# A change to a kernel

A Trainium2 kernel in Tile for eight cores. Each change is traced through the code before it is run; then its result is given, and at the end why.

## The inputs

From the reference program:

~~~python
D_MODEL = 1024
BATCH = 1
SEQ = 1024
DEPTH = 1
GRID_W = 64
CTX_LEN = 256
RET_HEADS = 4
RET_DK = D_MODEL // RET_HEADS
RET_DV = 2 * RET_DK
RET_CHUNK = 128
DIFF_DH = 64
DIFF_HEADS = D_MODEL // (2 * DIFF_DH)
DIFF_BLOCK = 128
D_FF = ((8 * D_MODEL // 3 + 127) // 128) * 128
CONV_W = 3
ROPE_BASE = 10000.0
LN_EPS = 1e-5
RET_Q = RET_HEADS * RET_DK
RET_V = RET_HEADS * RET_DV
DIFF_QK = DIFF_HEADS * 2 * DIFF_DH
DIFF_V = DIFF_HEADS * 2 * DIFF_DH
IN_SIZES = (RET_Q, RET_Q, RET_V, RET_V, DIFF_QK, DIFF_QK, DIFF_V, D_MODEL, D_MODEL)
N_IN = 2 * RET_Q + 2 * RET_V + 2 * DIFF_QK + DIFF_V + 2 * D_MODEL
kernel_name = 'hybrid_retention_diffattn_dit_layer'
_drawn_inputs = setup_float32
def setup_float32(seed: int = 0) -> dict:
    key = jax.random.key(0)
    ks = jax.random.split(key, 24)
    L, D = DEPTH, D_MODEL
    beta = (8.0 * DEPTH) ** -0.25
    def nrm(k, shape, scale):
        return scale * jax.random.normal(k, shape, jnp.float32)
    gamma0 = 1.0 - 2.0 ** (-5.0 - np.arange(RET_HEADS, dtype=np.float32))
    logit0 = jnp.asarray(np.log(gamma0 / (1.0 - gamma0)), jnp.float32)
    return {
        'x': nrm(ks[0], (BATCH, SEQ, D), 1.0),
        'c': nrm(ks[1], (BATCH, D), 1.0),
        'ctx': nrm(ks[2], (BATCH, CTX_LEN, D), 1.0),
        'c_ctx': nrm(ks[3], (D,), 1.0),
        'ln_in_g': 1.0 + nrm(ks[4], (D,), 0.02),
        'ln_in_b': nrm(ks[5], (D,), 0.02),
        'w_mod': nrm(ks[6], (L, D, 6 * D), 0.5 * D ** -0.5),
        'b_mod': nrm(ks[7], (L, 6 * D), 0.02),
        'w_in': nrm(ks[8], (L, D, N_IN), D ** -0.5),
        'b_gate': nrm(ks[9], (L, 2 * D), 0.02),
        'ret_decay_logit': logit0 + nrm(ks[10], (L, 2, RET_HEADS), 0.1),
        'diff_lambda': nrm(ks[11], (L, 4, DIFF_DH), 0.1),
        'diff_subln_g': 1.0 + nrm(ks[12], (L, 2 * DIFF_DH), 0.02),
        'w_ret_out': nrm(ks[13], (L, RET_V, D), RET_V ** -0.5),
        'w_diff_out': nrm(ks[14], (L, DIFF_V, D), DIFF_V ** -0.5),
        'w_o': nrm(ks[15], (L, D, D), beta * D ** -0.5),
        'ln1_g': 1.0 + nrm(ks[16], (L, D), 0.02),
        'ln1_b': nrm(ks[17], (L, D), 0.02),
        'w_up': nrm(ks[18], (L, D, 2 * D_FF), D ** -0.5),
        'conv_w': nrm(ks[19], (L, CONV_W, D_FF), CONV_W ** -0.5),
        'conv_b': nrm(ks[20], (L, D_FF), 0.02),
        'w_down': nrm(ks[21], (L, D_FF, D), beta * D_FF ** -0.5),
        'ln2_g': 1.0 + nrm(ks[22], (L, D), 0.02),
        'ln2_b': nrm(ks[23], (L, D), 0.02),
    }
def setup_float32(seed=0):
    import zlib
    import numpy as np
    out = dict(_drawn_inputs(seed))
    spreads = {}
    factors = {'ctx': 4.415,
     'c_ctx': 3.025,
     'ln_in_g': 2.85,
     'b_mod': 4.496,
     'b_gate': 49.618,
     'ret_decay_logit': 26.12,
     'diff_lambda': 8.0,
     'diff_subln_g': 64.0,
     'ln1_g': 7.673,
     'ln1_b': 7.745,
     'conv_b': 24.853,
     'ln2_g': 7.934,
     'ln2_b': 8.21,
     'ln_in_b': 5.235}
    for name, (base, spread) in spreads.items():
        noise = np.random.default_rng([zlib.crc32(name.encode()), seed]).standard_normal(out[name].shape)
        drawn = base * np.exp(spread * noise) if base else spread * noise
        out[name] = jnp.asarray(drawn.astype(out[name].dtype))
    for name, factor in factors.items():
        out[name] = (out[name] * factor).astype(out[name].dtype)
    return out
def setup_inputs():
    return {k: jnp.asarray(v).astype(jnp.bfloat16) for k, v in setup_float32(0).items()}
~~~

## The kernel

This version passes the check below. Parts that the changes do not touch are left out, as marked.

~~~python
import numpy as np
import ml_dtypes
from contextlib import ExitStack
import concourse.bass as bass
from concourse import mybir
BF = mybir.dt.bfloat16
F32 = mybir.dt.float32
F32R = mybir.dt.float32r
F16 = mybir.dt.float16
AF = mybir.ActivationFunctionType
OP = mybir.AluOpType
AX = mybir.AxisListType.X
EPS = 1e-5
ALPHA = 2.0 ** 0.25
GROUP = [list(range(8))]
OFF_QR, OFF_KR, OFF_VR, OFF_GR = 0, 1024, 2048, 4096
OFF_QD, OFF_KD, OFF_VD, OFF_GATE = 6144, 7168, 8192, 9216
NFF = 22
NW = 8
NW2 = 8
C_COSR, C_SINR = 0, 1024
C_WV = 2048
C_QF, C_QB = 2052, 2308
C_DP, C_DN = 2564, 3076
C_END = 3588
def input_shard_spec():
    m = ("core_a", "core_b", "hbm")
    return {"x": (None, m, None), "ctx": (None, m, None)}
def _axial(head_dim):
    half = head_dim // 2
    inv = (10000.0 ** (-(np.arange(0, half, 2, dtype=np.float32) / half))).astype(np.float32)
    row = np.repeat(np.arange(16, dtype=np.float32), 64)
    col = np.tile(np.arange(64, dtype=np.float32), 16)
    return np.concatenate([row[:, None] * inv, col[:, None] * inv], axis=-1)
# ... lines 35 to 50 left out
def _table_d():
    ad = np.tile(_axial(64).T, (4, 1))
    return np.concatenate([np.cos(ad), np.sin(ad)], axis=1).astype(np.float16)
def _table_i():
    t = np.zeros((128, 256), np.float32)
    t[:, 0:128] = np.eye(128)
    for p in range(128):
        if p % 64 < 32:
            t[p + 32, 128 + p] = -1.0
        else:
            t[p - 32, 128 + p] = 1.0
    return t
def kernel(tc, ins, outs):
    nc = tc.nc
    out = outs[0]
    V, S, G, T, SP = nc.vector, nc.scalar, nc.gpsimd, nc.tensor, nc.sync
# ... lines 67 to 79 left out
    with ExitStack() as es:
# ... lines 81 to 83 left out
        def B(name, dt=F32):
            return pp.tile([128, 512 if dt == F32 else 1024], dt, name=name, tag="B", bufs=8)
        def W(name, dt=BF):
            return wp.tile([128, 4096 if dt in (BF, F16) else 2048], dt, name=name, tag="W")
        def const(shape, dt, name):
            return cp.tile(shape, dt, name=name)
        def kv(ap, k=8):
            return ap.rearrange("p (k n) -> p k n", k=k)
        def rows(ap):
            return ap.rearrange("(n f) -> n f", f=128)
        def sync(a, b):
            tc.add_manual_dep(a.ins, b.ins.name, mybir.DependencyInfo(mybir.DependencyClass.Sync, mybir.DependencyReason.DATA), reason="pace")
        def after(a, b):
            tc.add_manual_dep(a.ins, b.ins.name, mybir.DependencyInfo(mybir.DependencyClass.NoSync, mybir.DependencyReason.DATA), reason="order")
        chain, gate = [], []
        def ld(o_, i_, depth=2):
            d = SP.dma_start(out=o_, in_=i_)
            if len(chain) >= depth:
                sync(d, chain[-depth])
            elif gate:
                sync(d, gate[0])
            chain.append(d)
            return d
# ... lines 107 to 110 left out
        def at(shape, dt, name):
            return ap_.tile(shape, dt, name=name)
        def et(shape, dt, name):
            return ep.tile(shape, dt, name=name)
        xo = W("xo")
        xown, cown = xo[:, 0:1024], xo[0:32, 1024:2048]
        SP.dma_start(out=xown, in_=x)
        SP.dma_start(out=cown, in_=ctx)
        vecA = const([16, 128], BF, "vecA")
        S.dma_start(out=vecA[0:8, :], in_=rows(ins["c"][0]))
        S.dma_start(out=vecA[8:16, :], in_=rows(ins["c_ctx"][:]))
        lg = const([128, 2], BF, "lg")
        S.dma_start(out=lg[:], in_=ins["ret_decay_logit"][0][:, bass.ds(hd, 1)].rearrange("a b -> b a").partition_broadcast(128).rearrange("p b a -> p (b a)"))
        wm1 = kv(xo[:, 2048:4096])
        SP.dma_start(out=wm1, in_=w_mod[:, :, bass.ds(pid * 256, 256)])
        identf = ep.tile([128, 256], F32, name="identf", tag="pt", bufs=10)
        SP.dma_start(out=identf[:], in_=tab_i[:, :])
        vec1 = const([80, 128], BF, "vec1")
        pos1, r = {}, 0
        for nm, ap, n in [("lig", ins["ln_in_g"][:], 8),
                          ("lib", ins["ln_in_b"][:], 8), ("bmod", ins["b_mod"][0], 48),
                          ("l1g", ins["ln1_g"][0], 8), ("l1b", ins["ln1_b"][0], 8)]:
            S.dma_start(out=vec1[r:r + n, :], in_=rows(ap))
            pos1[nm] = (r, r + n)
            r += n
        wqk = W("wqk", F16)
        wqkd = kv(wqk[:, 0:2048].bitcast(BF))
        SP.dma_start(out=wqkd[:, :, 128:256], in_=w_in[:, :, bass.ds(pid * 128 + OFF_KD, 128)])
        SP.dma_start(out=wqkd[:, :, 0:128], in_=w_in[:, :, bass.ds(pid * 128 + OFF_QD, 128)])
        tabd = wqk[:, 2048:4096]
        SP.dma_start(out=tabd, in_=tab_d[:, :])
        ident = const([128, 128], BF, "ident")
        ident16 = const([128, 128], F16, "ident16")
# ... lines 144 to 148 left out
        xT16 = const([128, 8, 160], F16, "xT16")
        HK = [(0, 3), (3, 6), (6, 8)]
        hxt = []
        for i, (a, b) in enumerate(HK):
            w = W("hx%d" % i, F16)
            hxt.append(w[:, 0:8 * (b - a) * 160].rearrange("p (r f) -> p r f", r=8))
        mhalf = const([128, 16], F32, "mhalf")
        G.memset(mhalf[:], -0.5)
        def rsqrt(dst, src, n, scale=None, np_=128):
            tmp = const([128, n], F32, "rs_" + dst.name)
            if scale is None:
                G.tensor_scalar(out=tmp[0:np_, :], in0=src, scalar1=EPS, scalar2=None, op0=OP.add)
            else:
                G.tensor_scalar(out=tmp[0:np_, :], in0=src, scalar1=scale, scalar2=EPS, op0=OP.mult, op1=OP.add)
            return G.tensor_tensor(out=dst[0:np_, :], in0=tmp[0:np_, :], in1=mhalf[0:np_, 0:n], op=OP.pow)
        mv = const([128, 2, 2], F32, "mv")
        G.memset(mv[:], 1.0)
        rs0 = const([128, 2], F32, "rs0")
        xrow = const([128, 1024], F16, "xrow")
        crow = ep.tile([32, 1024], F16, name="crow", tag="pt", bufs=10)
        srcs = [(xown, 128), (cown, 32)]
        for a, (src, np_) in enumerate(srcs):
            st = const([128, 2, 6], F32, "st%d" % a)
            for i in range(2):
                V.bn_stats(st[0:np_, i, :], src[:, i * 512:(i + 1) * 512])
            aggr = V.bn_aggr(mv[0:np_, a, :], st[0:np_].rearrange("p a b -> p (a b)"))
        after(V.tensor_copy(ident[:], identf[:, 0:128]), aggr)
        after(V.tensor_copy(ident16[:], identf[:, 0:128]), aggr)
# ... lines 177 to 179 left out
        S.copy(rotf[:], identf[:, 128:256])
        for a, (src, np_) in enumerate(srcs):
            xri = V.tensor_scalar(out=(xrow, crow)[a][:], in0=src, scalar1=mv[0:np_, a, 0:1], scalar2=rs0[0:np_, a:a + 1], op0=OP.subtract, op1=OP.mult)
        colA = const([128, 16], F32, "colA")
        ps = B("colps", BF)
        colT = T.transpose(ps[:, 0:16], vecA[:], ident[0:16, 0:16])
        V.tensor_copy(colA[:], ps[:, 0:16])
        cth = const([128, 16], F32, "cth")
        S.activation(cth[:], colA[:], AF.Tanh, scale=0.5)
        ch = const([128, 16], F32, "ch")
        V.tensor_scalar(out=ch[:], in0=colA[:], scalar1=0.5, scalar2=None, op0=OP.mult)
        condf = const([128, 16], F32, "condf")
        condi = V.scalar_tensor_tensor(out=condf[:], in0=cth[:], scalar=1.0, in1=ch[:], op0=OP.add, op1=OP.mult)
        after(condi, xri)
        cond = const([128, 8, 4], BF, "cond")
        V.tensor_copy(cond[:, :, 0:2].rearrange("p k s -> p s k"), condf[:].rearrange("p (s k) -> p s k", s=2))
        V.tensor_tensor(out=cond[:, :, 2:4].rearrange("p k s -> p s k"), in0=condf[:].rearrange("p (s k) -> p s k", s=2),
                        in1=cond[:, :, 0:2].rearrange("p k s -> p s k"), op=OP.subtract)
        ps = B("modps")
# ... lines 199 to 222 left out
        V.tensor_scalar(out=la[:], in0=lgf[:], scalar1=-1.0, scalar2=None, op0=OP.mult)
        V.tensor_tensor(out=lb_[:], in0=lgf[:], in1=la[:], op=OP.min)
        S.activation(le[:], lb_[:], AF.Exp)
        S.activation(ll[:], le[:], AF.Ln, bias=1.0)
        V.tensor_scalar(out=lm[:], in0=lgf[:], scalar1=0.0, scalar2=None, op0=OP.min)
        V.tensor_tensor(out=ld_[:], in0=lm[:], in1=ll[:], op=OP.subtract)
        col1 = const([128, 80], F32, "col1")
        ps = B("colps", BF)
        T.transpose(ps[:, 0:80], vec1[:], ident[0:80, 0:80])
        V.tensor_copy(col1[:], ps[:, 0:80])
        def c1(nm):
            return col1[:, pos1[nm][0]:pos1[nm][1]]
        hT = at([128, 8, 1024], BF, "hT")
# ... lines 236 to 239 left out
        GB = const([128, 2, 2, 8], F32, "GB")
        mdone = []
        cc0 = tc.collective(replica_groups=GROUP, shared_outs=[mod1r[:]] + hxt, sems=4)
        with cc0 as cc:
            incs = []
            for i, (a, b) in enumerate(HK):
                incs.append(cc.remote_dma_broadcast_einops(hxt[i], xT16[:, a:b, :].rearrange("p k t -> p (k t)"), remote_sem=cc.sems[i], repeat="R p f -> S p R f"))
                if i == 0:
                    incm = cc.remote_dma_broadcast_einops(mod1r[:], mod1[:], remote_sem=cc.sems[3], repeat="R p f -> S p R f")
            cc.wait_inc(cc.sems[3], incm, acquire=[mod1r[:]])
            m1 = mod1r[:].rearrange("p r (b s) -> p s (r b)", s=2)
            for s in range(2):
# ... lines 252 to 259 left out
            for i, (a, b) in enumerate(HK):
                cc.wait_inc(cc.sems[i], incs[i], acquire=[hxt[i]])
                hv = hxt[i].rearrange("p r (k t) -> p r k t", t=160)
                for k in range(a, b):
# ... lines 264 to 280 left out
        for nm, ap, n in [("bg", ins["b_gate"][0], 16), ("cb", ins["conv_b"][0], 22),
                          ("cw0", ins["conv_w"][0][0], 22), ("cw1", ins["conv_w"][0][1], 22),
                          ("cw2", ins["conv_w"][0][2], 22), ("sub", ins["diff_subln_g"][0], 1)]:
# ... lines 284 to 287 left out
        SP.dma_start(out=dl[:], in_=ins["diff_lambda"][0].partition_broadcast(128))
# ... lines 289 to 293 left out
        tabr = ep.tile([128, 1024], BF, name="tabr", tag="pt", bufs=10)
        tabm = ep.tile([128, 1024], BF, name="tabm", tag="pt", bufs=10)
        SP.dma_start(out=tabr[:, 0:516], in_=tab_r[:, C_WV:C_DP])
        SP.dma_start(out=tabm[:], in_=tab_r[:, C_DP:C_END])
# ... lines 298 to 308 left out
        def hx(k, h):
            return hT[:, k, h * 512:(h + 1) * 512]
        def hc(k):
            return hcT[:, k, :]
        def htok(k, tt):
            return hT[:, k, tt * 128:(tt + 1) * 128] if tt < 8 else hcT[:, k, (tt - 8) * 128:(tt - 7) * 128]
        late = []
        vaug = et([128, 10, 129], BF, "vaug")
# ... lines 317 to 322 left out
        late.append(G.memset(vaug[:, :, 128:129], 1.0))
        vr = at([128, 10, 256], BF, "vr")
        qT = at([128, 2, 1024], BF, "qT")
        kT = at([128, 2, 1280], BF, "kT")
        nmx = at([128, 2, 8, 3], F32, "nmx")
        Mz = et([128, 8, 128], BF, "Mz")
        late.append(G.memset(Mz[:], 0.0))
        for l_ in late:
            after(l_, hownl)
        oA = at([128, 8, 128], BF, "oA")
        yA = at([128, 8, 256], BF, "yA")
        sgA = at([128, 8, 256], BF, "sgA")
        oR = const([128, 8, 128], BF, "oR")
        wdif, wret, wo = [], [], []
        for lst, src, n, nm in [(wdif, w_dif, 2, "wdif"), (wret, w_ret, 4, "wret")]:
            for i in range(n):
                w = W("%s%d" % (nm, i))
                ld(w[:].rearrange("p (k n) -> p k n", k=4), src[:, i * 4:(i + 1) * 4, :])
                lst.append(w)
        ysR = W("ysR")
        V.memset(ysR[:, 0:1], 0.0)
        yR = ysR[:, 0:2048].rearrange("p (r f) -> p r f", r=8)
        sgR = ysR[:, 2048:4096].rearrange("p (r f) -> p r f", r=8)
        grp = [(1, 0), (1, 1), (0, 0), (0, 1)]
        qkps = [B("qdps%d" % i) for i in range(4)]
        kcps = B("kcps")
        def qk_mm(i, k):
            which, h = grp[i]
            T.matmul(qkps[i][:], wqkd[:, k, which * 128:(which + 1) * 128], hx(k, h), start=(k == 0), stop=(k == 7))
        rlast_ = []
        def rope_mul(i):
            which, h = grp[i]
            ab = []
            for o in range(2):
                t = tp.tile([128, 512], F32R, name="ropeab", tag="rf", bufs=4)
                V.tensor_tensor(out=t[:], in0=qkps[i][:], in1=tabd[:, o * 1024 + h * 512:o * 1024 + h * 512 + 512], op=OP.mult)
                ab.append(t)
            return ab
        def rope_dif(i, ab):
            which, h = grp[i]
            dstt = (qaug, kaug)[which]
            sl = slice(h * 512, h * 512 + 512)
            ps2 = B("rotps")
            T.matmul(ps2[:], identr[:], ab[0][:], start=True, stop=False)
            T.matmul(ps2[:], rotf[:], ab[1][:], start=False, stop=True)
            for c in range(2):
                pr = slice(c * 64, c * 64 + 64)
                rlast_.append(S.copy(dstt[c][pr, sl], ps2[pr, :]))
# ... lines 371 to 386 left out
        queue = []
        def pull(t):
            while queue and t > 0:
                c, f = queue.pop(0)
                f()
                t -= c
        def u_v(tt):
            ps = B("vps")
            for k in range(8):
                T.matmul(ps[:, 0:384], htok(k, tt), wvv[:, k, :], start=(k == 0), stop=(k == 7))
            S.copy(vaug[:, tt, 0:128], ps[:, 0:128])
            S.copy(vr[:, tt, :], ps[:, 128:384])
        tg = const([128, 16, 128], BF, "tg")
        bgh = const([128, 16], F32, "bgh")
        def u_tg(ct):
            ps = B("gtps")
            wv_ = wgate[ct // 4]
            for k in range(8):
                T.matmul(ps[:, 0:128], wv_[:, k, (ct % 4) * 128:(ct % 4 + 1) * 128], hown[:, k, :], start=(k == 0), stop=(k == 7))
            S.activation(tg[:, ct, :], ps[:, 0:128], AF.Tanh, scale=0.5, bias=bgh[:, ct:ct + 1])
        def u_gr(tt):
            ps = B("gps")
            for k in range(8):
                T.matmul(ps[:, 0:256], htok(k, tt), wgv[:, k, :], start=(k == 0), stop=(k == 7))
            th = tp.tile([128, 256], BF, name="th")
            S.activation(th[:], ps[:, 0:256], AF.Tanh, scale=0.5)
            V.scalar_tensor_tensor(out=sgA[:, tt, :], in0=th[:], scalar=1.0, in1=ps[:, 0:256], op0=OP.add, op1=OP.mult)
        rraw = {}
        def u_qr(which, h, j):
# ... lines 416 to 420 left out
            raw = tp.tile([128, 512], BF, name="rraw%d" % j, tag="rt", bufs=6)
            V.tensor_scalar(out=raw[:], in0=ps[:], scalar1=scl, scalar2=None, op0=OP.mult)
            rraw[j] = raw
            if j == 1:
                cos = tabc[:, C_COSR + h * 512:C_COSR + h * 512 + 512]
                sin = tabc[:, C_SINR + h * 512:C_SINR + h * 512 + 512]
                for j in range(2):
                    e = V if j == 0 else G
                    t1 = tp.tile([128, 512], BF, name="rt1%d" % j, tag="rt", bufs=6)
                    t2 = tp.tile([128, 512], BF, name="rt2%d" % j, tag="rt", bufs=6)
# ... lines 431 to 433 left out
        def u_kc(j):
            ps = B("kcps2")
            for k in range(8):
                T.matmul(ps[:, 0:256], wrv[:, k, 256 + j * 128:256 + (j + 1) * 128], hc(k), start=(k == 0), stop=(k == 7))
            S.activation(kT[:, j, 1024:1280], ps[:, 0:256], AF.Copy, scale=1.0 / 16)
        knat = at([128, 10, 256], BF, "knat")
        def u_kn(tt):
            ps = B("knps", BF)
            for j in range(2):
                T.transpose(ps[:, j * 128:(j + 1) * 128], kT[:, j, tt * 128:(tt + 1) * 128], ident[:])
            V.tensor_copy(knat[:, tt, :], ps[:, 0:256])
# ... lines 445 to 452 left out
        col2 = const([128, 105], F32, "col2")
        def c2(nm):
            return col2[:, pos2[nm][0]:pos2[nm][1]]
        lq = const([128, 2, 64], F32, "lq")
# ... lines 457 to 464 left out
        def small_params():
            ps = B("colps", BF)
            T.transpose(ps[:, 0:105], vec2[:], ident[0:105, 0:105])
            V.tensor_copy(col2[:], ps[:, 0:105])
            V.tensor_scalar(out=bgh[:], in0=c2("bg"), scalar1=0.5, scalar2=None, op0=OP.mult)
            after(V.tensor_tensor(out=lq[:], in0=dl[:, 0:4:2, :], in1=dl[:, 1:4:2, :], op=OP.mult), mdone[-1])
            V.tensor_reduce(ls[:], lq[:], axis=AX, op=OP.add)
            S.activation(lex[:], ls[:], AF.Exp)
            V.tensor_tensor(out=nlam[:], in0=lex[:, 1:2], in1=lex[:, 0:1], op=OP.subtract)
            V.tensor_scalar(out=nlam[:], in0=nlam[:], scalar1=-0.2, scalar2=None, op0=OP.add)
            V.tensor_scalar(out=sub8[:], in0=c2("sub"), scalar1=0.8, scalar2=None, op0=OP.mult)
        def decays():
            rlast = rlast_[-1]
            for s in range(2):
                after(S.activation(wvd[:, s * 2:s * 2 + 2], tabr[:, s * 2:s * 2 + 2], AF.Exp, scale=ld_[:, s:s + 1]), rlast)
                after(S.activation(qdec[:, s, :], tabr[:, 4 + s * 256:4 + (s + 1) * 256], AF.Exp, scale=ld_[:, s:s + 1]), rlast)
            after(S.activation(gC[:], ld_[:], AF.Exp, scale=256.0), rlast)
            mk1 = tp.tile([128, 512], BF, name="mk1", tag="rt", bufs=6)
            mk2 = tp.tile([128, 512], BF, name="mk2", tag="rt", bufs=6)
            after(S.activation(mk1[:], tabm[:, 0:512], AF.Exp, scale=ld_[:, 0:1]), rlast)
            after(S.activation(mk2[:], tabm[:, 512:1024], AF.Exp, scale=ld_[:, 1:2]), rlast)
            after(V.tensor_tensor(out=mk[:], in0=mk1[:], in1=mk2[:], op=OP.mult), mdone[-1])
            for r_ in range(2):
                d_ = mk[:, r_ * 384:r_ * 384 + 128]
                after(V.tensor_tensor(out=d_, in0=d_, in1=ident[:], op=OP.add), mdone[-1])
        def mx_unit(qt):
            for j in range(2):
                pss = []
                for c in range(2):
                    pr = slice(c * 64, c * 64 + 64)
                    ps = B("mxps")
                    T.matmul(ps[:], qaug[c][pr, qt * 128:(qt + 1) * 128], kaug[c][pr, j * 512:(j + 1) * 512], start=True, stop=True)
                    pss.append(ps)
                for c in range(2):
                    V.tensor_reduce(nmx[:, c, qt, j:j + 1], pss[c][:], axis=AX, op=OP.max, negate=True)
        def mx_ctx(q0):
            pss = []
            for c in range(2):
                ps = B("mxps")
                pss.append(ps)
            for j in range(2):
                for c in range(2):
                    pr = slice(c * 64, c * 64 + 64)
                    T.matmul(pss[c][:, j * 256:(j + 1) * 256], qaug[c][pr, (q0 + j) * 128:(q0 + j + 1) * 128], kaug[c][pr, 1024:1280], start=True, stop=True)
            for c in range(2):
                V.tensor_reduce(nmx[:, c, q0:q0 + 2, 2:3], pss[c][:].rearrange("p (a b) -> p a b", a=2), axis=AX, op=OP.max, negate=True)
        def mx_fin(half):
            hs = slice(half * 4, half * 4 + 4)
            for c, colp in [(0, 64), (1, 0)]:
                V.tensor_reduce(Mz[:, hs, colp:colp + 1], nmx[:, c, hs, :], axis=AX, op=OP.min)
            pull(1.0)
            ps = B("mzps", BF)
            for j in range(4):
                T.transpose(ps[:, j * 128:(j + 1) * 128], Mz[:, half * 4 + j, :], ident[:])
            sl = slice(half * 512, half * 512 + 512)
            V.tensor_copy(qaug[0][64:65, sl], ps[64:65, 0:512])
            V.tensor_copy(qaug[1][0:1, sl], ps[0:1, 0:512])
        ssq = at([128, 8], F32, "ssq")
        P = {}
        def sc_unit(half, kt):
            sl = slice(half * 512, half * 512 + 512)
            pt = ep.tile([128, 2, 512], BF, name="pt", tag="pt", bufs=10)
            for c in range(2):
                ps = B("scps")
                T.matmul(ps[:], kaug[c][:, kt * 128:(kt + 1) * 128], qaug[c][:, sl], start=True, stop=True)
                S.activation(pt[:, c, :], ps[:], AF.Exp, scale=0.125)
            P[half, kt] = pt
        osb = {}
        def pv_unit(half, j):
            qt = half * 4 + j
            if j == 0:
                osb[half] = tp.tile([128, 4, 128], F32, name="osb", bufs=1)
            ob = osb[half]
            ps = B("pvps")
            pv = ps[:].rearrange("p (c f) -> p c f", c=2)
            for c in range(2):
                for kt in range(10):
                    T.matmul(pv[:, c, 0:129], P[half, kt][:, c, j * 128:(j + 1) * 128], vaug[:, kt, :], start=(kt == 0), stop=(kt == 9))
            rc = tp.tile([128, 2], F32, name="rc")
            V.reciprocal(rc[:], pv[:, :, 128])
            rl = tp.tile([128, 1], F32, name="rl")
            V.tensor_tensor(out=rl[:], in0=rc[:, 1:2], in1=nlam[:], op=OP.mult)
            o1 = tp.tile([128, 128], F32, name="o1")
            V.tensor_scalar(out=o1[:], in0=pv[:, 1, 0:128], scalar1=rl[:], scalar2=None, op0=OP.mult)
            V.scalar_tensor_tensor(out=ob[:, j, :], in0=pv[:, 0, 0:128], scalar=rc[:, 0:1], in1=o1[:], op0=OP.mult, op1=OP.add)
            sq = tp.tile([128, 128], BF, name="sq")
            S.activation(sq[:], ob[:, j, :], AF.Square, accum_out=ssq[:, qt:qt + 1])
        rss = {}
        def o_rs(half):
            rss[half] = const([128, 4], F32, "rso%d" % half)
            rsqrt(rss[half], ssq[:, half * 4:half * 4 + 4], 4, scale=1.0 / 128)
        def o_fin(half):
            rs = rss[half]
            ps = B("otps", BF)
            for j in range(4):
                on = tp.tile([128, 128], BF, name="on")
                V.tensor_scalar(out=on[:], in0=osb[half][:, j, :], scalar1=rs[:, j:j + 1], scalar2=None, op0=OP.mult)
                T.transpose(ps[:, j * 128:(j + 1) * 128], on[:], ident[:])
            V.tensor_scalar(out=oA[:, half * 4:half * 4 + 4, :].rearrange("p a b -> p (a b)"), in0=ps[:, 0:512], scalar1=sub8[:], scalar2=None, op0=OP.mult)
        Sb = [[None] * 4 for _ in range(2)]
        S32 = [tp.tile([128, 512], F32, name="S32_%d" % s, tag="rf", bufs=4) for s in range(2)]
        def st_unit(i, s):
# ... lines 567 to 570 left out
            for r_ in range(2):
                vt = tp.tile([128, 256], BF, name="vt%d" % r_)
                V.tensor_scalar(out=vt[:], in0=vr[:, chunk * 2 + r_, :], scalar1=wvd[:, s * 2 + r_:s * 2 + r_ + 1], scalar2=None, op0=OP.mult)
                vts.append(vt)
            for j in range(2):
                for r_ in range(2):
                    T.matmul(ps[:, j * 256:(j + 1) * 256], knat[:, chunk * 2 + r_, j * 128:(j + 1) * 128], vts[r_][:], start=(r_ == 0), stop=(r_ == 1))
            if i == 0:
                V.tensor_copy(S32[s][:], ps[:])
            else:
                V.scalar_tensor_tensor(out=S32[s][:], in0=S32[s][:], scalar=gC[:, s:s + 1], in1=ps[:], op0=OP.mult, op1=OP.add)
            sb = at([128, 512], BF, "Sb%d_%d" % (s, tgt))
            S.copy(sb[:], S32[s][:])
            Sb[s][tgt] = sb
        ams, qfs = {}, {}
        def am_unit(n):
            ps = B("aps")
            for kt in range(2):
                for j in range(2):
                    T.matmul(ps[:, kt * 256:(kt + 1) * 256], kT[:, j, n * 256 + kt * 128:n * 256 + (kt + 1) * 128], qT[:, j, n * 256:(n + 1) * 256], start=(j == 0), stop=(j == 1))
            am = tp.tile([128, 512], BF, name="am", bufs=2)
            V.tensor_tensor(out=am[:], in0=ps[:], in1=mk[:], op=OP.mult)
            qf = tp.tile([128, 2, 2, 256], BF, name="qf", bufs=2)
            for s_ in range(2):
                for j in range(2):
                    V.tensor_tensor(out=qf[:, s_, j, :], in0=qT[:, j, n * 256:(n + 1) * 256], in1=qdec[:, s_, :], op=OP.mult)
            ams[n], qfs[n] = am, qf
        def y_unit(n):
            am, qf = ams[n], qfs[n]
            py = B("yps")
            for r_ in range(2):
                o = py[:, r_ * 256:(r_ + 1) * 256]
                for kt in range(2):
                    T.matmul(o, am[:, kt * 256 + r_ * 128:kt * 256 + (r_ + 1) * 128], vr[:, n * 2 + kt, :], start=(kt == 0), stop=False)
                for s in range(2):
                    for j in range(2):
                        T.matmul(o, qf[:, s, j, r_ * 128:(r_ + 1) * 128], Sb[s][n][:, j * 256:(j + 1) * 256], start=False, stop=(s == 1 and j == 1))
            S.copy(yA[:, n * 2:n * 2 + 2, :].rearrange("p a b -> p (a b)"), py[:])
        mm = const([128, 32], F32, "mm")
        growt = [const([128, 1024], BF, "grow%d" % i) for i in range(2)]
        ones = const([128, 128], BF, "ones")
        late.append(V.memset(ones[:], 1.0))
        after(late[-1], mdone[-1])
        def u_mm():
            m2 = mod2r[:].rearrange("p r b -> p (r b)")
            V.tensor_tensor(out=mm[:], in0=m2, in1=bm[:, 16:48], op=OP.add)
        def u_grow(gi, half):
            lo, sc_ = ((0, 0.5), (24, 1.0))[gi]
            ps = B("growps")
            dgs = []
            for j in range(4):
                dg = tp.tile([128, 128], BF, name="dg", bufs=2)
                V.tensor_scalar(out=dg[:], in0=ident[:], scalar1=mm[:, lo + half * 4 + j:lo + half * 4 + j + 1], scalar2=sc_, op0=OP.mult, op1=OP.mult)
                dgs.append(dg)
            for j in range(4):
                T.matmul(ps[:, j * 128:(j + 1) * 128], ones[:], dgs[j][:], start=True, stop=True)
            S.copy(growt[gi][:, half * 512:(half + 1) * 512], ps[:])
        small_params()
        for qt in range(4):
            mx_unit(qt)
            pull(1.6)
        for q0 in range(0, 4, 2):
            mx_ctx(q0)
            pull(1.0)
        mx_fin(0)
        ps = B("mod2ps")
        for b in range(4):
            for k in range(8):
                T.matmul(ps[:, b * 4:b * 4 + 4], wm2v[:, k, b * 128:(b + 1) * 128], cond[:, k, :], start=(k == 0), stop=(k == 7))
        V.tensor_reduce(mod2[:], ps[:, 0:16].rearrange("p (b h s) -> p b s h", b=4, h=2)[:, :, 0, :], axis=AX, op=OP.add)
        with tc.collective(replica_groups=GROUP, shared_outs=[mod2r[:]], sems=1) as cc:
            inc = cc.remote_dma_broadcast_einops(mod2r[:], mod2[:], remote_sem=cc.sems[0], repeat="R p f -> S p R f")
            cc.wait_inc(cc.sems[0], inc, acquire=[mod2r[:]])
        queue += tg_units
        for kt in range(10):
            sc_unit(0, kt)
            if kt % 2 == 1 and kt < 8:
                mx_unit(4 + kt // 2)
            pull(0.8)
        mx_ctx(4)
        mx_ctx(6)
        pull(1.0)
        mx_fin(1)
        for j in range(4):
            pv_unit(0, j)
            pull(1.0)
        pull(20)
        u_mm()
        queue += qr_units
        o_rs(0)
        decays()
        for kt in range(10):
            sc_unit(1, kt)
            pull(1.8)
            if kt == 2:
                o_fin(0)
            if kt >= 6:
                u_grow((kt - 6) // 2, kt % 2)
        pull(100)
        queue += gr_units[:4]
        for tt in (8, 9):
# ... lines 672 to 676 left out
        for j in range(4):
            pv_unit(1, j)
            if j < 3:
                st_unit(j + 1, 0)
                pull(0.3)
                st_unit(j + 1, 1)
        o_rs(1)
        am_unit(0)
        pull(2.0)
        am_unit(1)
        pull(2.0)
        o_fin(1)
        with tc.collective(replica_groups=GROUP, shared_outs=[oR[:], ysR[:]], sems=3, stream="a2a") as cc:
            i1 = cc.remote_dma_broadcast_einops(oR[:], oA[:], remote_sem=cc.sems[0], rearrange="R p S f -> S p R f")
            y_unit(0)
            am_unit(2)
            y_unit(1)
            am_unit(3)
            y_unit(2)
            y_unit(3)
            queue += gr_units[4:]
            i3 = cc.remote_dma_broadcast_einops(yR, yA[:], remote_sem=cc.sems[2], rearrange="R p S f -> S p R f")
            pull(100)
            i2 = cc.remote_dma_broadcast_einops(sgR, sgA[:], remote_sem=cc.sems[1], rearrange="R p S f -> S p R f")
            cc.wait_inc(cc.sems[0], i1, acquire=[oR[:]])
            dummy = const([128, 1], BF, "dummy")
            gate2 = G.tensor_copy(dummy[:], oR[:, 0, 0:1])
            cc.wait_inc(cc.sems[2], i3, acquire=[yR])
            cc.wait_inc(cc.sems[1], i2, acquire=[sgR])
        sEarly.close()
        wp2 = es.enter_context(tc.sbuf_pool(name="wring2", bufs=1, reuse_waits="tile"))
        tk = es.enter_context(tc.sbuf_pool(name="tok", bufs=1, reuse_waits="tile"))
        order = ["E0", "E1", "E2", "E3", "E4", "E5", "E6"] + (["E7"] if NW2 == 8 else []) + ["W"] * 7 + ["E0", "E1", "W", "E2", "E3", "E4", "E5", "E6"]
        def W2(name):
            t = order.pop(0)
            if t == "W":
                return wp.tile([128, 4096], BF, name=name, tag="W")
            return wp2.tile([128, 4096], BF, name=name, tag=t)
        for i in range(2):
            w = W2("wo%d" % i)
            ld(w[:].rearrange("p (k n) -> p k n", k=4), w_o[:, i * 4:(i + 1) * 4, :])
            wo.append(w)
        def tt_(shape, dt, name, bufs=1):
            return tk.tile(shape, dt, name=name, bufs=bufs)
        def upload(base, name):
            res = []
            for i in range(6):
                n = 512 if i < 5 else 256
                w = W2(name + str(i))
                wv_ = w[:, 0:8 * n].rearrange("p (k n) -> p k n", k=8)
                if name == "wupg" and i == 2:
                    gate[:] = [gate2]
                    chain.clear()
                ld(wv_, w_up[:, :, base + i * 512:base + i * 512 + n])
                res.append(wv_)
            return res
        wgt = upload(2816, "wupg")
        rowt = {}
        for nm in ["ln_in_g", "ln_in_b", "ln1_g", "ln1_b", "ln2_g", "ln2_b"]:
            ap = ins[nm][:] if nm.startswith("ln_in") else ins[nm][0]
            rowt[nm] = tt_([128, 1024], BF, "row_" + nm)
            sync(SP.dma_start(out=rowt[nm][:], in_=ap.partition_broadcast(128)), gate2)
        GB2 = const([128, 2, 8], F32, "GB2")
        sc2 = const([128, 8], F32, "sc2c")
        V.tensor_scalar(out=sc2[:], in0=mm[:, 16:24], scalar1=1.0, scalar2=None, op0=OP.add)
        V.tensor_tensor(out=GB2[:, 0, :], in0=c1("l1g"), in1=sc2[:], op=OP.mult)
        tb3 = const([128, 8], F32, "tb3")
        V.tensor_tensor(out=tb3[:], in0=c1("l1b"), in1=sc2[:], op=OP.mult)
        V.tensor_tensor(out=GB2[:, 1, :], in0=tb3[:], in1=mm[:, 8:16], op=OP.add)
        axr = tt_([128, 1024], BF, "axr")
        V.tensor_tensor(out=axr[:], in0=xrow[:], in1=rowt["ln_in_g"][:], op=OP.mult)
        V.tensor_tensor(out=axr[:], in0=axr[:], in1=rowt["ln_in_b"][:], op=OP.add)
        V.tensor_scalar(out=axr[:], in0=axr[:], scalar1=ALPHA, scalar2=None, op0=OP.mult)
        z2 = tt_([128, 8, 128], BF, "z2")
        for ct in range(8):
            ps = B("ydps")
            for k in range(8):
                T.matmul(ps[:, 0:128], wdif[k // 4][:, (k % 4) * 1024 + ct * 128:(k % 4) * 1024 + (ct + 1) * 128], oR[:, k, :], start=(k == 0), stop=(k == 7))
            V.scalar_tensor_tensor(out=z2[:, ct, :], in0=tg[:, 8 + ct, :], scalar=1.0, in1=ps[:, 0:128], op0=OP.add, op1=OP.mult)
        mvy = tt_([128, 4, 2], F32, "mvy")
        for h in range(4):
            sty = tt_([128, 6], F32, "sty", bufs=2)
            V.bn_stats(sty[:], yR[:, 2 * h:2 * h + 2, :].rearrange("p a b -> p (a b)"))
            V.bn_aggr(mvy[:, h, :], sty[:])
        rsy = const([128, 4], F32, "rsy")
        rsqrt(rsy, mvy[:, :, 1], 4)
        V.tensor_scalar(out=rsy[:], in0=rsy[:], scalar1=0.5, scalar2=None, op0=OP.mult)
        ysT = tt_([128, 16, 128], BF, "ysT")
        for h in range(4):
            yn = tt_([128, 512], BF, "yn", bufs=2)
            V.tensor_scalar(out=yn[:], in0=yR[:, 2 * h:2 * h + 2, :].rearrange("p a b -> p (a b)"), scalar1=mvy[:, h, 0:1], scalar2=rsy[:, h:h + 1], op0=OP.subtract, op1=OP.mult)
            ys = tt_([128, 512], BF, "ys", bufs=2)
            V.tensor_tensor(out=ys[:], in0=yn[:], in1=sgR[:, 2 * h:2 * h + 2, :].rearrange("p a b -> p (a b)"), op=OP.mult)
            ps = B("ystps", BF)
            for j in range(4):
                T.transpose(ps[:, j * 128:(j + 1) * 128], ys[:, j * 128:(j + 1) * 128], ident[:])
            S.copy(ysT[:, h * 4:h * 4 + 4, :].rearrange("p a b -> p (a b)"), ps[:, 0:512])
        zT = tt_([128, 8, 128], BF, "zT")
        for ct in range(8):
            ps = B("yrps")
            for k in range(16):
                T.matmul(ps[:, 0:128], wret[k // 4][:, (k % 4) * 1024 + ct * 128:(k % 4) * 1024 + (ct + 1) * 128], ysT[:, k, :], start=(k == 0), stop=(k == 15))
            z1 = tt_([128, 128], BF, "z1", bufs=2)
            V.scalar_tensor_tensor(out=z1[:], in0=tg[:, ct, :], scalar=1.0, in1=ps[:, 0:128], op0=OP.add, op1=OP.mult)
            V.tensor_tensor(out=zT[:, ct, :], in0=z1[:], in1=z2[:, ct, :], op=OP.add)
        def res_ln(ps, grow, res, name):
            r1 = tt_([128, 1024], BF, "ln_r")
            stt = tt_([128, 2, 6], F32, name + "st")
            for i in range(2):
                sl = slice(i * 512, (i + 1) * 512)
                V.tensor_tensor(out=r1[:, sl], in0=ps[i][:], in1=grow[:, sl], op=OP.mult)
                V.tensor_tensor(out=r1[:, sl], in0=r1[:, sl], in1=res[:, sl], op=OP.add)
                V.bn_stats(stt[:, i, :], r1[:, sl])
            mvv = tt_([128, 2], F32, name + "mv")
            V.bn_aggr(mvv[:], stt[:].rearrange("p a b -> p (a b)"))
            rs = const([128, 1], F32, name + "rs")
            rsqrt(rs, mvv[:, 1:2], 1)
            xh = tt_([128, 1024], BF, name + "xh")
            V.tensor_scalar(out=xh[:], in0=r1[:], scalar1=mvv[:, 0:1], scalar2=rs[:], op0=OP.subtract, op1=OP.mult)
            return xh
        ps = [B("mixps%d" % i) for i in range(2)]
        for i in range(2):
            for k in range(8):
                T.matmul(ps[i][:], zT[:, k, :], wo[k // 4][:, (k % 4) * 1024 + i * 512:(k % 4) * 1024 + (i + 1) * 512], start=(k == 0), stop=(k == 7))
        xh1 = res_ln(ps, growt[0], axr, "ln1")
        h2 = tt_([128, 8, 130], BF, "h2")
        pst = [B("h2ps%d" % i, BF) for i in range(2)]
        for k in range(8):
            T.transpose(pst[k % 2][:, k // 2 * 128:(k // 2 + 1) * 128], xh1[:, k * 128:(k + 1) * 128], ident[:])
        for k in range(8):
            src = pst[k % 2][:, k // 2 * 128:(k // 2 + 1) * 128]
            if k % 2:
                S.activation(h2[:, k, 1:129], src, AF.Identity, scale=GB2[:, 0, k:k + 1], bias=GB2[:, 1, k:k + 1])
# ... lines 810 to 815 left out
        with tc.collective(replica_groups=GROUP, shared_outs=[edges[:]], sems=1) as cc:
            inc = cc.remote_dma_broadcast_einops(edges[:, 1:9, :], edge[:].rearrange("p k t -> p (k t)"), remote_sem=cc.sems[0], repeat="R p f -> S p R f")
            cc.wait_inc(cc.sems[0], inc, acquire=[edges[:]])
        ev = edges[:].rearrange("p s (k t) -> p s k t", t=2)
        V.tensor_copy(h2[:, :, 0:1], ev[:, bass.ds(pid, 1), :, 1:2].rearrange("p s k t -> p (s k) t"))
        V.tensor_copy(h2[:, :, 129:130], ev[:, bass.ds(pid + 2, 1), :, 0:1].rearrange("p s k t -> p (s k) t"))
        ax1 = tt_([128, 1024], BF, "ax1")
        G.tensor_scalar(out=rowt["ln1_g"][:], in0=rowt["ln1_g"][:], scalar1=ALPHA, scalar2=None, op0=OP.mult)
        G.tensor_scalar(out=rowt["ln1_b"][:], in0=rowt["ln1_b"][:], scalar1=ALPHA, scalar2=None, op0=OP.mult)
        G.tensor_tensor(out=ax1[:], in0=xh1[:], in1=rowt["ln1_g"][:], op=OP.mult)
        G.tensor_tensor(out=ax1[:], in0=ax1[:], in1=rowt["ln1_b"][:], op=OP.add)
        gat = tt_([128, NFF, 128], BF, "gat")
        wut = upload(0, "wupu")
        wdn = []
        for i in range(6):
            n = 4 if i < 5 else 2
            w = W2("wdn%d" % i)
            wv_ = w[:, 0:n * 1024].rearrange("p (k n) -> p k n", k=n)
            ld(wv_, w_down[:, i * 4:i * 4 + n, :])
            wdn.append(wv_)
        for g4 in range(6):
            n = 4 if g4 < 5 else 2
            ps = B("gaps")
            for j in range(n):
                for k in range(8):
                    T.matmul(ps[:, j * 128:(j + 1) * 128], wgt[g4][:, k, j * 128:(j + 1) * 128], h2[:, k, 1:129], start=(k == 0), stop=(k == 7))
            S.copy(gat[:, g4 * 4:g4 * 4 + n, :].rearrange("p a b -> p (a b)"), ps[:, 0:n * 128])
        act = tt_([128, NFF, 128], BF, "act")
        for g3 in range(8):
            n = 3 if g3 < 7 else 1
            ps = B("upps")
            a3 = tt_([128, 3, 128], BF, "a3", bufs=2)
            for j in range(n):
                t = g3 * 3 + j
                u = ps[:, j * 130:(j + 1) * 130]
                for k in range(8):
                    T.matmul(u, wut[t // 4][:, k, (t % 4) * 128:(t % 4 + 1) * 128], h2[:, k, :], start=(k == 0), stop=(k == 7))
            for j in range(n):
                t = g3 * 3 + j
                u = ps[:, j * 130:(j + 1) * 130]
                a1 = tt_([128, 128], F32, "a1", bufs=2)
                a2 = tt_([128, 128], F32, "a2", bufs=2)
                S.activation(a1[:], u[:, 1:129], AF.Identity, scale=c2("cw1")[:, t:t + 1], bias=c2("cb")[:, t:t + 1])
                V.scalar_tensor_tensor(out=a2[:], in0=u[:, 0:128], scalar=c2("cw0")[:, t:t + 1], in1=a1[:], op0=OP.mult, op1=OP.add)
                V.scalar_tensor_tensor(out=a3[:, j, :], in0=u[:, 2:130], scalar=c2("cw2")[:, t:t + 1], in1=a2[:], op0=OP.mult, op1=OP.add)
            ge = tt_([128, 3, 128], BF, "ge", bufs=2)
            S.activation(ge[:, 0:n, :], a3[:, 0:n, :], AF.Gelu)
            V.tensor_tensor(out=act[:, g3 * 3:g3 * 3 + n, :], in0=ge[:, 0:n, :], in1=gat[:, g3 * 3:g3 * 3 + n, :], op=OP.mult)
        ps = [B("dnps%d" % i) for i in range(2)]
        for i in range(2):
            for t in range(NFF):
                T.matmul(ps[i][:], act[:, t, :], wdn[t // 4][:, t % 4, i * 512:(i + 1) * 512], start=(t == 0), stop=(t == NFF - 1))
        xh2 = res_ln(ps, growt[1], ax1, "ln2")
        fin = tt_([128, 1024], BF, "fin")
        o = out[0].rearrange("(t p) d -> p t d", p=128)
        for i in range(2):
            sl = slice(i * 512, (i + 1) * 512)
            every = W2("every%d" % i)
            ev_ = every[:].rearrange("p (r f) -> p r f", r=8)
            V.tensor_tensor(out=fin[:, sl], in0=xh2[:, sl], in1=rowt["ln2_g"][:, sl], op=OP.mult)
            V.tensor_tensor(out=fin[:, sl], in0=fin[:, sl], in1=rowt["ln2_b"][:, sl], op=OP.add)
            with tc.collective(replica_groups=GROUP, shared_outs=[every[:]], sems=1) as cc:
                inc = cc.remote_dma_broadcast_einops(ev_, fin[:, sl], remote_sem=cc.sems[0], repeat="R p f -> S p R f")
                cc.wait_inc(cc.sems[0], inc, acquire=[every[:]])
            SP.dma_start(out=o[:, :, sl], in_=ev_)
~~~

## The check

Each version is built for the chip and then run in the instruction-level simulator with its race detector on. The run must end, and the outputs must be finite and agree with the reference within bounds. A version can fail by a data race, a semaphore race, a deadlock, NaN or inf, wrong values, a read of memory that it has not written, or a refusal by the build. The simulator fills memory that was never written with NaN and refuses most reads of bytes that still belong to an earlier tile. Tile gives a tile its slot at its first write; tiles of one tag take their slots in the order in which the code first writes them, while other ready work may be reordered; a deadlock over slots is found when the kernel is built. The race detector takes semaphore waits and drains, with what follows from them, as order. Queue order serves between TensorE's matmuls and transposes, except in the row-tile case below; on another engine it does not order a compute instruction's write after an earlier compute instruction's read, whatever the distance. It also counts as data races, when nothing orders them, two engines on one PSUM bank and 32-partition quadrant, reads included; two matmuls from different row tiles of one tiling mode into one bank and quadrant; and two Pool instructions in which different Q7 cores both read or both write the same 16 partitions, the cores being counted from each operand's start partition. A wait on an engine's compute instruction covers its earlier compute instructions. Most reads of SBUF or PSUM bytes last written under another tensor's name are refused, padding included.

## Change 1, to the kernel above

~~~diff
--- before.py
+++ after.py
@@ -155,11 +155,10 @@
         mhalf = const([128, 16], F32, "mhalf")
         G.memset(mhalf[:], -0.5)
         def rsqrt(dst, src, n, scale=None, np_=128):
+            if scale is None:
+                return G.scalar_tensor_tensor(out=dst[0:np_, :], in0=src, scalar=EPS, in1=mhalf[0:np_, 0:n], op0=OP.add, op1=OP.pow)
             tmp = const([128, n], F32, "rs_" + dst.name)
-            if scale is None:
-                G.tensor_scalar(out=tmp[0:np_, :], in0=src, scalar1=EPS, scalar2=None, op0=OP.add)
-            else:
-                G.tensor_scalar(out=tmp[0:np_, :], in0=src, scalar1=scale, scalar2=EPS, op0=OP.mult, op1=OP.add)
+            G.tensor_scalar(out=tmp[0:np_, :], in0=src, scalar1=scale, scalar2=EPS, op0=OP.mult, op1=OP.add)
             return G.tensor_tensor(out=dst[0:np_, :], in0=tmp[0:np_, :], in1=mhalf[0:np_, 0:n], op=OP.pow)
         mv = const([128, 2, 2], F32, "mv")
         G.memset(mv[:], 1.0)
@@ -331,6 +330,8 @@
             after(l_, hownl)
         oA = at([128, 8, 128], BF, "oA")
         yA = at([128, 8, 256], BF, "yA")
+        ysA = at([128, 8, 6], F32, "ysA")
+        ysT_ = const([128, 8, 6], F32, "ystR")
         sgA = at([128, 8, 256], BF, "sgA")
         oR = const([128, 8, 128], BF, "oR")
         wdif, wret, wo = [], [], []
@@ -508,11 +509,11 @@
                     T.matmul(pss[c][:, j * 256:(j + 1) * 256], qaug[c][pr, (q0 + j) * 128:(q0 + j + 1) * 128], kaug[c][pr, 1024:1280], start=True, stop=True)
             for c in range(2):
                 V.tensor_reduce(nmx[:, c, q0:q0 + 2, 2:3], pss[c][:].rearrange("p (a b) -> p a b", a=2), axis=AX, op=OP.max, negate=True)
-        def mx_fin(half):
+        def mx_fin(half, mid):
             hs = slice(half * 4, half * 4 + 4)
             for c, colp in [(0, 64), (1, 0)]:
                 V.tensor_reduce(Mz[:, hs, colp:colp + 1], nmx[:, c, hs, :], axis=AX, op=OP.min)
-            pull(1.0)
+            mid()
             ps = B("mzps", BF)
             for j in range(4):
                 T.transpose(ps[:, j * 128:(j + 1) * 128], Mz[:, half * 4 + j, :], ident[:])
@@ -606,6 +607,8 @@
                     for j in range(2):
                         T.matmul(o, qf[:, s, j, r_ * 128:(r_ + 1) * 128], Sb[s][n][:, j * 256:(j + 1) * 256], start=False, stop=(s == 1 and j == 1))
             S.copy(yA[:, n * 2:n * 2 + 2, :].rearrange("p a b -> p (a b)"), py[:])
+            for r_ in range(2):
+                V.bn_stats(ysA[:, n * 2 + r_, :], py[:, r_ * 256:(r_ + 1) * 256])
         mm = const([128, 32], F32, "mm")
         growt = [const([128, 1024], BF, "grow%d" % i) for i in range(2)]
         ones = const([128, 128], BF, "ones")
@@ -632,7 +635,7 @@
         for q0 in range(0, 4, 2):
             mx_ctx(q0)
             pull(1.0)
-        mx_fin(0)
+        mx_fin(0, lambda: pull(1.0))
         ps = B("mod2ps")
         for b in range(4):
             for k in range(8):
@@ -650,8 +653,11 @@
         mx_ctx(4)
         mx_ctx(6)
         pull(1.0)
-        mx_fin(1)
-        for j in range(4):
+        def early_pv():
+            pv_unit(0, 0)
+            pv_unit(0, 1)
+        mx_fin(1, early_pv)
+        for j in range(2, 4):
             pv_unit(0, j)
             pull(1.0)
         pull(20)
@@ -685,22 +691,24 @@
         pull(2.0)
         am_unit(1)
         pull(2.0)
-        o_fin(1)
-        with tc.collective(replica_groups=GROUP, shared_outs=[oR[:], ysR[:]], sems=3, stream="a2a") as cc:
-            i1 = cc.remote_dma_broadcast_einops(oR[:], oA[:], remote_sem=cc.sems[0], rearrange="R p S f -> S p R f")
+        with tc.collective(replica_groups=GROUP, shared_outs=[oR[:], ysR[:], ysT_[:]], sems=4, stream="a2a") as cc:
             y_unit(0)
             am_unit(2)
             y_unit(1)
+            o_fin(1)
+            i1 = cc.remote_dma_broadcast_einops(oR[:], oA[:], remote_sem=cc.sems[0], rearrange="R p S f -> S p R f")
             am_unit(3)
             y_unit(2)
             y_unit(3)
             queue += gr_units[4:]
+            i4 = cc.remote_dma_broadcast_einops(ysT_[:], ysA[:], remote_sem=cc.sems[3], rearrange="R p S f -> S p R f")
             i3 = cc.remote_dma_broadcast_einops(yR, yA[:], remote_sem=cc.sems[2], rearrange="R p S f -> S p R f")
             pull(100)
             i2 = cc.remote_dma_broadcast_einops(sgR, sgA[:], remote_sem=cc.sems[1], rearrange="R p S f -> S p R f")
             cc.wait_inc(cc.sems[0], i1, acquire=[oR[:]])
             dummy = const([128, 1], BF, "dummy")
             gate2 = G.tensor_copy(dummy[:], oR[:, 0, 0:1])
+            cc.wait_inc(cc.sems[3], i4, acquire=[ysT_[:]])
             cc.wait_inc(cc.sems[2], i3, acquire=[yR])
             cc.wait_inc(cc.sems[1], i2, acquire=[sgR])
         sEarly.close()
@@ -718,6 +726,11 @@
             wo.append(w)
         def tt_(shape, dt, name, bufs=1):
             return tk.tile(shape, dt, name=name, bufs=bufs)
+        rowt = {}
+        for nm in ["ln_in_g", "ln_in_b", "ln1_g", "ln1_b", "ln2_g", "ln2_b"]:
+            ap = ins[nm][:] if nm.startswith("ln_in") else ins[nm][0]
+            rowt[nm] = tt_([128, 1024], BF, "row_" + nm)
+            sync(SP.dma_start(out=rowt[nm][:], in_=ap.partition_broadcast(128)), gate2)
         def upload(base, name):
             res = []
             for i in range(6):
@@ -731,11 +744,6 @@
                 res.append(wv_)
             return res
         wgt = upload(2816, "wupg")
-        rowt = {}
-        for nm in ["ln_in_g", "ln_in_b", "ln1_g", "ln1_b", "ln2_g", "ln2_b"]:
-            ap = ins[nm][:] if nm.startswith("ln_in") else ins[nm][0]
-            rowt[nm] = tt_([128, 1024], BF, "row_" + nm)
-            sync(SP.dma_start(out=rowt[nm][:], in_=ap.partition_broadcast(128)), gate2)
         GB2 = const([128, 2, 8], F32, "GB2")
         sc2 = const([128, 8], F32, "sc2c")
         V.tensor_scalar(out=sc2[:], in0=mm[:, 16:24], scalar1=1.0, scalar2=None, op0=OP.add)
@@ -747,17 +755,9 @@
         V.tensor_tensor(out=axr[:], in0=xrow[:], in1=rowt["ln_in_g"][:], op=OP.mult)
         V.tensor_tensor(out=axr[:], in0=axr[:], in1=rowt["ln_in_b"][:], op=OP.add)
         V.tensor_scalar(out=axr[:], in0=axr[:], scalar1=ALPHA, scalar2=None, op0=OP.mult)
-        z2 = tt_([128, 8, 128], BF, "z2")
-        for ct in range(8):
-            ps = B("ydps")
-            for k in range(8):
-                T.matmul(ps[:, 0:128], wdif[k // 4][:, (k % 4) * 1024 + ct * 128:(k % 4) * 1024 + (ct + 1) * 128], oR[:, k, :], start=(k == 0), stop=(k == 7))
-            V.scalar_tensor_tensor(out=z2[:, ct, :], in0=tg[:, 8 + ct, :], scalar=1.0, in1=ps[:, 0:128], op0=OP.add, op1=OP.mult)
         mvy = tt_([128, 4, 2], F32, "mvy")
         for h in range(4):
-            sty = tt_([128, 6], F32, "sty", bufs=2)
-            V.bn_stats(sty[:], yR[:, 2 * h:2 * h + 2, :].rearrange("p a b -> p (a b)"))
-            V.bn_aggr(mvy[:, h, :], sty[:])
+            V.bn_aggr(mvy[:, h, :], ysT_[:, 2 * h:2 * h + 2, :].rearrange("p a b -> p (a b)"))
         rsy = const([128, 4], F32, "rsy")
         rsqrt(rsy, mvy[:, :, 1], 4)
         V.tensor_scalar(out=rsy[:], in0=rsy[:], scalar1=0.5, scalar2=None, op0=OP.mult)
@@ -771,6 +771,12 @@
             for j in range(4):
                 T.transpose(ps[:, j * 128:(j + 1) * 128], ys[:, j * 128:(j + 1) * 128], ident[:])
             S.copy(ysT[:, h * 4:h * 4 + 4, :].rearrange("p a b -> p (a b)"), ps[:, 0:512])
+        z2 = tt_([128, 8, 128], BF, "z2")
+        for ct in range(8):
+            ps = B("ydps")
+            for k in range(8):
+                T.matmul(ps[:, 0:128], wdif[k // 4][:, (k % 4) * 1024 + ct * 128:(k % 4) * 1024 + (ct + 1) * 128], oR[:, k, :], start=(k == 0), stop=(k == 7))
+            V.scalar_tensor_tensor(out=z2[:, ct, :], in0=tg[:, 8 + ct, :], scalar=1.0, in1=ps[:, 0:128], op0=OP.add, op1=OP.mult)
         zT = tt_([128, 8, 128], BF, "zT")
         for ct in range(8):
             ps = B("yrps")
@@ -850,14 +856,17 @@
                 u = ps[:, j * 130:(j + 1) * 130]
                 for k in range(8):
                     T.matmul(u, wut[t // 4][:, k, (t % 4) * 128:(t % 4 + 1) * 128], h2[:, k, :], start=(k == 0), stop=(k == 7))
+            a1 = tt_([128, 3, 128], BF, "a1", bufs=3)
+            a2 = tt_([128, 3, 128], BF, "a2", bufs=3)
             for j in range(n):
                 t = g3 * 3 + j
-                u = ps[:, j * 130:(j + 1) * 130]
-                a1 = tt_([128, 128], F32, "a1", bufs=2)
-                a2 = tt_([128, 128], F32, "a2", bufs=2)
-                S.activation(a1[:], u[:, 1:129], AF.Identity, scale=c2("cw1")[:, t:t + 1], bias=c2("cb")[:, t:t + 1])
-                V.scalar_tensor_tensor(out=a2[:], in0=u[:, 0:128], scalar=c2("cw0")[:, t:t + 1], in1=a1[:], op0=OP.mult, op1=OP.add)
-                V.scalar_tensor_tensor(out=a3[:, j, :], in0=u[:, 2:130], scalar=c2("cw2")[:, t:t + 1], in1=a2[:], op0=OP.mult, op1=OP.add)
+                S.activation(a1[:, j, :], ps[:, j * 130 + 1:j * 130 + 129], AF.Identity, scale=c2("cw1")[:, t:t + 1], bias=c2("cb")[:, t:t + 1])
+            for j in range(n):
+                t = g3 * 3 + j
+                V.scalar_tensor_tensor(out=a2[:, j, :], in0=ps[:, j * 130:j * 130 + 128], scalar=c2("cw0")[:, t:t + 1], in1=a1[:, j, :], op0=OP.mult, op1=OP.add)
+            for j in range(n):
+                t = g3 * 3 + j
+                V.scalar_tensor_tensor(out=a3[:, j, :], in0=ps[:, j * 130 + 2:j * 130 + 130], scalar=c2("cw2")[:, t:t + 1], in1=a2[:, j, :], op0=OP.mult, op1=OP.add)
             ge = tt_([128, 3, 128], BF, "ge", bufs=2)
             S.activation(ge[:, 0:n, :], a3[:, 0:n, :], AF.Gelu)
             V.tensor_tensor(out=act[:, g3 * 3:g3 * 3 + n, :], in0=ge[:, 0:n, :], in1=gat[:, g3 * 3:g3 * 3 + n, :], op=OP.mult)
~~~

### Trace

1. Hunks, in order.
 - `rsqrt`: the no-scale path becomes one `G.scalar_tensor_tensor`, and its `tmp` goes.
 - New tiles `ysA` ([128,8,6] F32, attn pool) and `ysT_` (same shape, constant pool, name "ystR").
 - `mx_fin` takes a callback. Half 0 keeps `pull(1.0)`; half 1 runs `pv_unit(0, 0)` and `pv_unit(0, 1)` there.
 - `y_unit` gains two `V.bn_stats` on `py`.
 - The "a2a" collective has four semaphores and sends `i4`; `o_fin(1)` and `i1` move inside, behind `y_unit(1)`.
 - The `rowt` loads move ahead of `upload(2816, "wupg")`.
 - `mvy` is aggregated from `ysT_`; the `z2` block moves below the `ysT` block.
 - `a1`, `a2` become BF [128,3,128] with `bufs=3`, and the loop over j splits into three.

2. `rsqrt`. Printed no-scale calls are `rsqrt(rsy, mvy[:, :, 1], 4)` and `rsqrt(rs, mvv[:, 1:2], 1)`; the one for `rs0` is among lines left out. For `rsy`, in0 is [128,4] F32 with step 2, in1 is `mhalf[0:128, 0:4]`, and the result is (var + EPS) pow -0.5. That equals the old pair in value and operand order. All operands are in SBUF, so the ban on Pool touching PSUM is not met. Both tensors start at partition 0, so each Q7 core works on its own 16 partitions. Is the combined instruction legal on Pool with `pow`? Pool executed `add` and `pow` separately before. The Trainium skill does not say whether Pool has the combined form. This stays an open risk of a build refusal.

3. That hunk also removes an intermediate: the old second instruction read `tmp` after the first wrote it. With one instruction there is no such dependency left. `mhalf` is written by `G.memset(mhalf[:], -0.5)` before every use, so no bytes lack a writer.

4. `ysA`: who writes all eight rows? `y_unit(n)` writes `ysA[:, n * 2 + r_, :]`: n=0 gives rows 0 and 1, n=2 gives 4 and 5, n=3 gives 6 and 7. All four `y_unit` calls precede `i4` in the code. Each reads `py[:, r_*256:(r_+1)*256]`, 256 fp32 values, giving six numbers; py is exactly one 512-word bank.

5. Could `S.copy(yA..., py[:])` and the new VectorE reads of the same bank collide? ScalarE-read with VectorE-read is a collision on hardware, as the Trainium skill's PSUM page says. Both accesses are of one tile, `py`, and Tile orders any same-bank pair of two engines within a tensor. The copy and the statistics run one after the other. The bank is released only after both, and the next B tile to take it waits.

6. The receive side. `i4` maps `ysA` [p, S, f] to `ysT_` [p, R, f] as `i3` maps `yA` to `yR`. Row 2h and row 2h+1 at the receiver are the two 256-wide halves of head h, matching `yR[:, 2 * h:2 * h + 2, :]`. `V.bn_aggr(mvy[:, h, :], ...)` gets 12 contiguous floats, the two-set form already used on `st0`. Two sets of 256 cover the same 512 values, in fp32 before the bf16 rounding of `yA`; the difference is rounding only.

7. Semaphores: `sems=4`, with i1 on 0, i2 on 1, i3 on 2, i4 on 3, one increment stream each. `cc.wait_inc(cc.sems[3], i4, acquire=[ysT_[:]])` stands before the block ends, and `mvy` reads after it. `ysT_` is in `shared_outs`, is used for nothing else and has its own constant tile, so no other tensor's bytes are met. The source `ysA` dies at `sEarly.close()`, after the wait, and the pool's reuse waits cover its accessors.

8. `o_fin(1)` now lies after `y_unit(1)`. It reads `osb[1]`, written by the four `pv_unit(1, j)`, and `rss[1]` from `o_rs(1)`; both precede it. `oA` rows 4..7 are written there and rows 0..3 in `o_fin(0)`, so `i1` sends a complete tile. PSUM order becomes yps, aps, yps, otps, aps, yps, yps; none waits on a later one. The `am` ring of 2: am2 needs `y_unit(0)`, am3 needs `y_unit(1)`, both earlier.

9. Early `pv_unit`. It reads `P[0, 0..9]`, all issued by the ten `sc_unit(0, kt)` calls. It reads `vaug[:, 0..9]`, written by `u_v`, partly or wholly from the queue. Is one lost `pull(1.0)` before it dangerous? `pull` pops at least one entry while the queue is non-empty: 4 + 2 + 1 pulls, then ten, then one make at least 18 entries before the first `pv_unit`. Ten `u_v` fit if they head the queue; its initial filling is left out, so that position is not shown. The count leaves a margin of eight.

10. Its slots: `osb[0]` is the single "osb" buffer, first written in `pv_unit(0, 0)`; `osb[1]` comes after `o_fin(0)`. In tag "pt", ten slots hold `identf`, `crow`, `tabr`, `tabm`, then P. P[0,8] and P[0,9] can need slots freed by `decays()`, later in code. Does early_pv close a cycle? The reads of `tabr` and `tabm` depend on `ld_`, `rlast` and the "rt" tiles `mk1`, `mk2`, which precede the rotary tiles in the code. They need no P, no `pv` and no B tile, so ready work may run them while P[0,8] waits. No edge from `decays()` to the early units was added. The transposes of `mzps` wait for `Mz` and for a bank after two `pv` banks, which drain on P and `nlam`. The half-1 columns of `qaug` are not read by them.

11. Fewer pulls follow in the `pv` loop (two, not four), but `pull(20)` and later `pull(100)` precede the retention units, so postponed units still run before `st_unit`. The `tg` reads come much later. `u_mm` runs directly, after the mod2 collective.

12. `rowt`: same six DMAs, same names, same `sync(..., gate2)`. They now stand before the wupg loads on SP, so wupg 0 and 1 may start later. Does `gate2` depend on those loads? It depends on `i1`, hence on `oA` at all cores, which uses none of `wgt`. The `wo` loads stay ahead. At i == 2 the `gate` assignment and `chain.clear()` still work, since rowt DMAs never enter `chain`. No cycle.

13. `z2` is written before `zT` reads it, and `oR`, `tg` and `wdif` persist to there. The removed `sty` had no other reader.

14. `a1`, `a2`: for g3=0, j=0..2 reads `ps` columns 1..128, 131..258, 261..388; the last column anywhere is 389 of 512. At g3=7, n=1, only slice 0 is written and `ge` reads `a3[:, 0:1, :]`. ScalarE and VectorE share the bank `ps` under the ordering of step 5. Rounding to bf16 touches values that end in bf16 `a3` anyway, so the added error is small. Space: 2 x 3 x 768 = 4608 bytes against 2 x 2 x 512 = 2048, so about 2.5 KiB more plus 192 + 192; the pool total cannot be formed from the printed lines.

15. Weighing. No order, semaphore, slot or value fault follows from the printed lines. The riskiest new access is VectorE's read of `py` beside `S.copy`, closed by Tile's bank ordering within one tensor; the received `ysT_` is closed by its `wait_inc`. What remains is the Pool form in `rsqrt`, an unformed space total and the queue's hidden filling. The forecast is a pass, with a build refusal as the likeliest alternative.

Verdict before the run: it passes the check (chance of passing: 72 in 100).

### Result

The version was refused by the build.

~~~text
ValueError: I-168: Engine Pool is invalid for TensorScalarPtr instruction. Must be DVE. A scalar_tensor_tensor runs only on the Vector engine (DVE), and the compiler refuses the program. Use nc.vector.scalar_tensor_tensor
~~~

## Trying a fix

Step 2 found it: I-168 refuses `G.scalar_tensor_tensor` in `rsqrt`'s `scale is None` path, since Pool lacks that form. No other printed line has it. The repair restores there the Pool `tensor_scalar` and `tensor_tensor` pair already accepted; moving `pow` to VectorE would rest on an untried form.

~~~diff
--- before.py
+++ after.py
@@ -157,5 +157,7 @@
         def rsqrt(dst, src, n, scale=None, np_=128):
             if scale is None:
-                return G.scalar_tensor_tensor(out=dst[0:np_, :], in0=src, scalar=EPS, in1=mhalf[0:np_, 0:n], op0=OP.add, op1=OP.pow)
+                tmp = const([128, n], F32, "rs_" + dst.name)
+                G.tensor_scalar(out=tmp[0:np_, :], in0=src, scalar1=EPS, scalar2=None, op0=OP.add)
+                return G.tensor_tensor(out=dst[0:np_, :], in0=tmp[0:np_, :], in1=mhalf[0:np_, 0:n], op=OP.pow)
             tmp = const([128, n], F32, "rs_" + dst.name)
             G.tensor_scalar(out=tmp[0:np_, :], in0=src, scalar1=scale, scalar2=EPS, op0=OP.mult, op1=OP.add)
~~~

Both restored instructions are in the version that passed, with the same operands and the same small `tmp` tiles, so I-168 has no printed source left. The refusal may have hidden a second fault: the enlarged `a1` and `a2` against the space left, a slot wait around the early `pv_unit` calls, or the unseen start of `queue`. Each looks sound from the printed lines, so a pass is likelier than not. Chance of passing: 77 in 100.

The patched version was refused by the build.

~~~text
ValueError: Not enough space for pool "tok" with 57.59375 kb per partition, max_allocated=0 in MemoryType.SB. There was 56.65625 kb per partition left
Pool allocated at kernel.py:718
~~~

### A second try, on top of the first

The Pool refusal is gone; the first try's cause held, and a fault it hid now shows. The message says pool "tok" needs 57.59375 kb per partition with 56.65625 left: 0.9375 kb, or 960 bytes, too much. Step 14 left that total open. `a1` and `a2` each grew from two buffers of 512 bytes to three of 768, 4608 bytes in all against 2048; the removed `sty` gives back little. `bufs=3` on those two lines sets it off. A repair must free 960 bytes. Two buffers for one tile free only 768; two for both free 1536. Two was the earlier count, and the split loops and three-column tiles, the aim of that hunk, stay. Shrinking other "tok" tiles would alter code outside the change.

~~~diff
--- before.py
+++ after.py
@@ -859,6 +859,6 @@
                 for k in range(8):
                     T.matmul(u, wut[t // 4][:, k, (t % 4) * 128:(t % 4 + 1) * 128], h2[:, k, :], start=(k == 0), stop=(k == 7))
-            a1 = tt_([128, 3, 128], BF, "a1", bufs=3)
-            a2 = tt_([128, 3, 128], BF, "a2", bufs=3)
+            a1 = tt_([128, 3, 128], BF, "a1", bufs=2)
+            a2 = tt_([128, 3, 128], BF, "a2", bufs=2)
             for j in range(n):
                 t = g3 * 3 + j
~~~

"tok" falls by 1536 bytes, 1.5 kb, to 56.09375 kb, under the 56.65625 left by 0.5625 kb. With two buffers, group g3 + 2 waits for group g3's readers of `a1` and `a2`, all earlier in code, so no slot cycle arises. Later checks may still find what the build hid: a slot deadlock around the early `pv_unit` calls, or a value error from the bf16 intermediates. Neither follows from the printed lines. Chance of passing: 84 in 100.

The patched version passed the check.

The run confirms that the patched version builds and passes. It was not run on a chip. The patch cures both faults. It gives up the fused instruction, one line of the change, and the third buffer of `a1` and `a2`, which could have let a third group overlap. Cutting `yn` and `ys` to `bufs=1` would free 2048 bytes instead, at the cost of their overlap. Each hunk was needed: the first, run alone, was refused for space, and without it the refusal I-168 would return. The second was not run alone.

## Why change 1 failed

The first deciding rule comes from the message: Pool has no scalar_tensor_tensor, whatever the operands' shapes, their memory or the operation. The kernel before the change was protected because it split the work into two instructions that Pool accepts.

The second comes from the build's report: the tags of a pool, each counted as its largest tile times its `bufs`, must fit in the SBUF that earlier pools leave on each partition. Before the change the smaller `a1` and `a2` kept the total under that limit.

On a chip. The build refuses this version, so no program exists and nothing reaches a chip.

The trace in hindsight. Step 2 reached the right line and asked the right question, "Is the combined instruction legal on Pool with `pow`?", then left it as "an open risk of a build refusal". The support offered, that Pool "executed `add` and `pow` separately before", shows that two other instructions are legal and says nothing about a third.

The printed code gave a hint, not a proof: before the change all printed `scalar_tensor_tensor` calls were on `V`, while `G` had only `memset`, `tensor_scalar`, `tensor_tensor` and `tensor_copy`.

Step 14 counted the growth of `a1` and `a2` rightly and said that the total could not be formed. Step 15 kept the "unformed space total" as a risk, yet forecast a pass. Of the three points that step 15 left open, the Pool form and the space total turned out to be faults.

Step 10 is loose. It names `rlast` among what the reads of `tabr` and `tabm` depend on, yet says that they need no B tile, although the printed entries of `rlast_` are copies out of the B tile `rotps`; that these reads run before P[0,8] was assumed, not shown. Step 1 is wrong in a detail: `i1` already stood inside the collective and only moved down, while `o_fin(1)` moved in. Step 9 leaves the filling of `queue` unproved, as it says. The patched version passes the check with the early `pv_unit` calls unchanged.

To carry over. When an edit fuses two Pool instructions into one, treat the fused form as a new instruction and check that Pool accepts it; `scalar_tensor_tensor` is accepted on the Vector engine only. When an edit also enlarges tiles or their `bufs`, treat a pool total that cannot be formed as a real chance of a refusal.
